# A change to a kernel

A Trainium2 kernel in raw Bass. Each change is traced through the code before it is run; then its result is given, and at the end why.

## The inputs

From the reference program:

~~~python
D_MODEL = 1024
BATCH = 1
SEQ = 1024
DEPTH = 1
CHUNK = 64
N_LEFT_CHUNKS = 8
BAND_CHUNKS = N_LEFT_CHUNKS + 1
BAND = BAND_CHUNKS * CHUNK
LEFT_PAD = N_LEFT_CHUNKS * CHUNK
MIX_WIDTH = D_MODEL
CONV_WIDTH = MIX_WIDTH // 2
ATTN_WIDTH = MIX_WIDTH - CONV_WIDTH
HEAD_DIM = 64
N_HEADS = ATTN_WIDTH // HEAD_DIM
CONV_GROUPS = 8
CONV_K = 3
REL_CLIP = 128
D_FF = -(-8 * D_MODEL // (3 * 256)) * 256
PROJ_WIDTH = 3 * CONV_WIDTH + 3 * ATTN_WIDTH
EPS = 1e-6
NEG_INF = -1e30
kernel_name = "hybrid_shortconv_chunkattn_sandwich_trunk"
_drawn_inputs = setup_inputs
def setup_inputs(seed: int = 0) -> dict:
    key = jax.random.key(seed)
    ks = jax.random.split(key, 14)
    f32 = jnp.float32
    def gain(k, n):
        return 1.0 + 0.1 * jax.random.normal(k, (DEPTH, n), f32)
    return {
        "x": jax.random.normal(ks[0], (BATCH, SEQ, D_MODEL), f32),
        "w_in": jax.random.normal(ks[1], (DEPTH, D_MODEL, PROJ_WIDTH), f32) * D_MODEL ** -0.5,
        "w_conv": jax.random.normal(ks[2], (DEPTH, CONV_WIDTH, CONV_K), f32) * CONV_K ** -0.5,
        "rel_bias": 0.5 * jax.random.normal(ks[3], (DEPTH, N_HEADS, 2 * REL_CLIP + 1), f32),
        "g_conv_out": gain(ks[4], CONV_WIDTH),
        "g_attn_out": gain(ks[5], ATTN_WIDTH),
        "w_out": jax.random.normal(ks[6], (DEPTH, MIX_WIDTH, D_MODEL), f32) * MIX_WIDTH ** -0.5,
        "g_pre_mix": gain(ks[7], D_MODEL),
        "g_post_mix": gain(ks[8], D_MODEL),
        "g_pre_ffn": gain(ks[9], D_MODEL),
        "g_post_ffn": gain(ks[10], D_MODEL),
        "w_ffn_in": jax.random.normal(ks[11], (DEPTH, D_MODEL, 2 * D_FF), f32) * D_MODEL ** -0.5,
        "w_ffn_out": jax.random.normal(ks[12], (DEPTH, D_FF, D_MODEL), f32) * D_FF ** -0.5,
    }
def setup_inputs(seed=0):
    import zlib
    import numpy as np
    out = dict(_drawn_inputs(seed))
    spreads = {}
    factors = {}
    for name, (base, spread) in spreads.items():
        noise = np.random.default_rng([zlib.crc32(name.encode()), seed]).standard_normal(out[name].shape)
        drawn = base * np.exp(spread * noise) if base else spread * noise
        out[name] = __import__('jax').numpy.asarray(drawn.astype(out[name].dtype))
    for name, factor in factors.items():
        out[name] = (out[name] * factor).astype(out[name].dtype)
    return out
~~~

## The kernel

This version passes the check below. Parts that the changes do not touch are left out, as marked.

~~~python
from contextlib import ExitStack, contextmanager
import concourse.bass as bass
from concourse import mybir
F32 = mybir.dt.float32
F32R = mybir.dt.float32r
I32 = mybir.dt.int32
ALU = mybir.AluOpType
ACT = mybir.ActivationFunctionType
P = 128
EPS = 1e-6
NEG = -1e30
class Chain:
    def __init__(self, engine, sem):
        self.engine, self.sem, self.count, self.base = engine, sem, 0, 0
    def __call__(self, instruction):
        instruction.then_inc(self.sem, 1)
        self.count += 1
        self.engine.wait_ge(self.sem, self.base + self.count)
    @contextmanager
    def loop(self, i, rounds, per_round):
        before = self.count
        self.base = i * per_round
        yield
        assert self.count - before == per_round, (self.count - before, per_round)
        self.base = 0
        self.count = before + rounds * per_round
# ... lines 27 to 39 left out
def trunk_layer(nc, x, w_in, w_conv, rel_bias, g_conv_out, g_attn_out, w_out, g_pre_mix, g_post_mix,
                g_pre_ffn, g_post_ffn, w_ffn_in, w_ffn_out, out):
    _, SEQ, D = x.shape
    _, CONV, TAPS = w_conv.shape
    _, HEADS, REL = rel_bias.shape
    ATTN = g_attn_out.shape[1]
    FF = w_ffn_out.shape[1]
    HD = ATTN // HEADS
    CLIP = (REL - 1) // 2
    CHUNK = 64
    LEFT = 8 * CHUNK
    NT = SEQ // P
    KT = D // P
    PAIRS = HEADS // 2
    UNITS = 2 * NT
    BAND = LEFT + P
    STEPS = UNITS + 2
    HALF = SEQ // 2
    NF = FF // P
    assert CONV // P == PAIRS and NT == 8 and KT == 8 and HD == 64 and D == SEQ == 1024 and NF == 22
    OUT0 = 6 * PAIRS
    PASSES = [(0, 1, 2), (3, 4, 5), (6, 7)]
    ROWS = [0, 1, 2, 4, 5, 6, 7, 3]
    FIN0 = OUT0 + len(PASSES) * KT
    FOUT0 = FIN0 + 2 * NF
    NOUT = len(PASSES) * KT
# ... lines 66 to 70 left out
    x2_d = nc.dram_tensor("x2_scratch", [SEQ, D], F32, kind="Internal").ap()
    ERW = BAND + P - 1
    ext_d = nc.dram_tensor("bias_scratch", [HEADS, ERW], F32, kind="Internal").ap()
    ctx = ExitStack()
    with ctx:
        def sb(name, shape, dt=F32):
            return ctx.enter_context(nc.sbuf_tensor(name, shape, dt))
        def sem(name):
            return ctx.enter_context(nc.semaphore(name))
        hT = sb("hT", [P, 2, KT, SEQ], F32R)
        ws = sb("ws", [P, 4, 2, D], F32R)
        raw = sb("raw", [P, 2, D])
        arena = sb("arena", [P, NF * SEQ])
        misc = sb("misc", [P, 4 * BAND])
        ident = sb("ident", [P, P])
        group = sb("group", [P, 2])
        params = sb("params", [P, PAIRS, 5])
        cur = sb("cur", [P, 5])
        nmax = sb("nmax", [P, 2])
        lsum = sb("lsum", [P, UNITS])
        osq = sb("osq", [P, UNITS])
        omax = sb("omax", [P, 1])
        o_raw = sb("o_raw", [P, NT, P])
        o_eps = sb("o_eps", [P, UNITS])
        ssq = sb("ssq", [P, 32])
        var = sb("var", [P, 16])
        rst = sb("rst", [P, 16])
        newt = sb("newt", [P, 16])
        newt_pool = sb("newt_pool", [P, 2, 16])
        var_pool = sb("var_pool", [P, 1])
        xrs = sb("xrs", [P, NT])
        yrs = sb("yrs", [P, NT])
        x2rs = sb("x2rs", [P, NT])
        crs = sb("crs", [P, 16])
        gate = sb("gate", [P, 1])
        sq_junk = sb("sq_junk", [P, HD])
        psum = ctx.enter_context(nc.psum_tensor("psum", [P, 4 * 1024], F32))
        PP = [psum[:, n * 1024:(n + 1) * 1024] for n in range(4)]
        def row(n, width=SEQ, at=0):
            return arena[:, n * SEQ + at:n * SEQ + at + width]
        yT = 0
        BIAS = 8
        QN, KN, VN, Q, K, V = 13, 14, 15, 16, 17, 18
        CV, CU, CR = 19, 20, 21
        cu = row(CU, SEQ + TAPS - 1)
        bias = arena[:, BIAS * SEQ:BIAS * SEQ + HEADS * BAND]
        s_sb = [misc[:, n * BAND:(n + 1) * BAND] for n in range(2)]
        pT = [misc[:, (2 + n) * BAND:(3 + n) * BAND] for n in range(2)]
        turned = misc[:, :].rearrange("p (h b) -> p h b", b=BAND)
        ext = row(CR, ERW)[0:HEADS, :]
        relb = row(CU, REL)[0:HEADS, :]
        JUNK = CV
        GPRE = VN
        YS, XS, GPM, GPF, H_O = (8, 9, 10), (11, 12, 17, 18), 13, 14, (15, 16)
        sil = [misc[:, n * SEQ:(n + 1) * SEQ] for n in range(2)]
        a3 = arena[:, :].rearrange("p (f s) -> p f s", s=SEQ)
        x2t = [a3[:, 2 * n:2 * n + 2, 0:HALF] for n in range(4)]
        yt = [a3[:, 8 + 2 * n:10 + 2 * n, 0:HALF] for n in range(4)]
        hflat = hT[:, :, :, :].rearrange("p a k s -> p (a k s)")
        def banks_for_h(n):
            if n < NT:
                return {5: (1536, 1024), 7: (2560, 1024)}.get(n, (1024 * (n % 4), 512) if n < 4 else (0, 512))
            return {0: (2048, 512), 1: (2048, 512), 2: (2048, 512), 3: (0, 512), 4: (1024, 512),
                    5: (512, 1024), 6: (2560, 1024), 7: (512, 1024)}[n - NT]
        def h_psum(n, half):
            at, step = banks_for_h(n)
            return psum[:, at + half * step:at + half * step + 512]
        def h_parts(part, n):
            at, step = banks_for_h(n)
            to = hT[:, part, :, n % NT * P:(n % NT + 1) * P]
            if step == 512:
                return [(psum[:, at:at + 1024].rearrange("p (k s) -> p k s", s=P), to)]
            return [(h_psum(n, half).rearrange("p (k s) -> p k s", s=P), to[:, 4 * half:4 * half + 4, :])
                    for half in range(2)]
        def split_ahead(c):
            if c < 2 * KT:
                return [c + 1]
            return [c + 1, c + 2] if c == 2 * KT else [c + 2] if c + 2 < NOUT else []
        def ffn_slot(g):
            return (2, 0, 1, 3)[g % 4]
        def mix_slot(c):
            return c % (4 if c // KT == 2 else 2)
        def a_slot(a, width, phase):
            if phase == "mix" and width <= 256:
                return tuple(ws[:, 3, a // 2, at:at + width] for at in (a % 2 * 512, a % 2 * 512 + 256))
            if phase == "mix":
                both = ws[:, 3, a, :]
            else:
                both = hflat[:, a * 1024:(a + 1) * 1024]
            return both[:, 0:width], both[:, 512:512 + width]
        x_landed = [sem(f"x_landed{n}") for n in range(NT)]
        gpre_landed = sem("gpre_landed")
        const_landed = sem("const_landed")
        rel_landed = sem("rel_landed")
        ext_stored = sem("ext_stored")
        bias_landed = sem("bias_landed")
        ext_ready = sem("ext_ready")
        consts_made = sem("consts_made")
        bias_turned = sem("bias_turned")
        bias_ready = sem("bias_ready")
        raw_landed = [sem(f"raw_landed{n}") for n in range(2)]
        w_hi = sem("w_hi")
        w_split = sem("w_split")
        chunk_used = sem("chunk_used")
        x_sq = sem("x_sq")
        x_rs = sem("x_rs")
        h_ready = sem("h_ready")
        hT_psum = sem("hT_psum")
        hT_hi = sem("hT_hi")
        hT_done = sem("hT_done")
        proj_free = sem("proj_free")
        vT_psum = sem("vT_psum")
        v_ready = sem("v_ready")
        qk_ready = sem("qk_ready")
        scores_psum = sem("scores_psum")
        biased = sem("biased")
        exp_done = sem("exp_done")
        pT_psum = sem("pT_psum")
# ... lines 189 to 231 left out
        def keys(u):
            i = u // 2
            first = max(0, i - LEFT // P)
            return first, (i - first + 1) * P
        CONV_AT = 13
        @block.sync
        def _(sp):
            def load(slot, src):
                sp.dma_start(raw[:, slot, :].rearrange("p (k n) -> p k n", k=KT) if len(src.shape) == 3
                             else raw[:, slot, :], src).then_inc(raw_landed[slot], 16)
            def free(g):
                sp.wait_ge(w_split, g - 1)
            def col(w, at):
                return w[:, :, bass.ds(at, P)]
            def load_x(i):
                sp.dma_start(row(XS[i % 4]), x_d[i * P:(i + 1) * P, :]).then_inc(xr_landed[i % 4], 16)
            X_AFTER = {16: 4, 18: 5, 19: 6, 23: 7}
# ... lines 249 to 259 left out
            with sp.Fori(0, PAIRS - 1) as t:
                for f, at in enumerate((o_hc, o_cg, o_q + P, o_bg, o_k + P, o_v + P)):
                    free(t * 6 + 3 + f)
                    load((3 + f) % 2, col(win_d, t * P + at))
            for f, at in enumerate((o_hc, o_cg, o_bg)):
                free(OUT0 - 3 + f)
                load((OUT0 - 3 + f) % 2, win_d[:, :, at + (PAIRS - 1) * P:at + PAIRS * P])
            for g in range(OUT0, FIN0):
                m = ROWS[(g - OUT0) % KT]
# ... lines 269 to 296 left out
        def _(pool):
            pool.dma_start(relb, rel_bias[0]).then_inc(rel_landed, 16)
            with nc.allow_non_contiguous_dma("a few small parameters"):
# ... lines 300 to 303 left out
                pool.dma_start(params[:, :, 4:5], g_attn_out[0].rearrange("(t p o) -> p t o", p=P, o=1)
                               ).then_inc(const_landed, 16)
            nc.gpsimd.memset(ident[:, :], 0.0).then_inc(consts_made, 1)
            pool.wait_ge(consts_made, 1)
            nc.gpsimd.affine_select(out=ident[:, :], in_=ident[:, :], compare_op=ALU.not_equal, fill=1.0,
                                    base=0, pattern=[[-1, P]], channel_multiplier=1).then_inc(consts_made, 1)
            pool.wait_ge(consts_made, 2)
# ... lines 311 to 325 left out
            def factors_to(y, v, n, done, value):
                rsqrt_steps(nc.gpsimd, chain, y, v, newt_pool[:, 0, 0:n], newt_pool[:, 1, 0:n],
                            lambda last: last.then_inc(done, 1))
                pool.wait_ge(done, value)
            def x_factors(first, end, value):
                pool.wait_ge(x_sq, end)
                v = crs[:, first:end]
                chain(nc.gpsimd.tensor_scalar(v, ssq[:, first:end], 1.0 / D, EPS, ALU.mult, ALU.add))
                factors_to(xrs[:, first:end], v, end - first, x_rs, value)
            x_factors(2, 4, 1)
            pool.wait_ge(ext_stored, 16)
# ... lines 337 to 350 left out
            pool.wait_ge(bias_ready, 1)
            nc.gpsimd.memset(b3[CHUNK:P, :, 0:CHUNK], NEG).then_inc(bias_ready, 1)
            def conv_norm_factors(t):
                pool.wait_ge(conv_var, t + 1)
                factors_to(crs[:, :], var[:, :], 16, conv_factors, t + 1)
            def o_norm_factors(t):
                pool.wait_ge(o_var, t + 1)
                factors_to(rst[:, :], o_eps[:, :], UNITS, o_rs, t + 1)
            for t in range(PAIRS - 1):
                conv_norm_factors(t)
                o_norm_factors(t)
            o_norm_factors(PAIRS - 1)
            conv_norm_factors(PAIRS - 1)
            def norm_factor(i, sums, factors, done):
                chain(nc.gpsimd.tensor_scalar(var_pool[:, :], sums[:, i:i + 1], 1.0 / D, EPS, ALU.mult, ALU.add))
                factors_to(factors[:, i:i + 1], var_pool[:, :], 1, done, i + 1)
            def y_factor(i):
                pool.wait_ge(y_sq, i + 1)
                norm_factor(i, ssq[:, 8:16], yrs, y_rs)
            def x2_factor(i):
                pool.wait_ge(x2_sq, i + 1)
                norm_factor(i, ssq[:, 16:24], x2rs, x2_rs)
            y, x2 = y_factor, x2_factor
            for step, i in ((y, 0), (y, 1), (x2, 0), (y, 2), (x2, 1), (x2, 2), (y, 3), (y, 4), (x2, 3),
                            (y, 5), (x2, 4), (x2, 5), (y, 6), (y, 7), (x2, 6), (x2, 7)):
                step(i)
            pool.wait_ge(act_done, NF)
            pool.dma_start(sil[0], g_post_ffn[0].partition_broadcast(P)).then_inc(gffn_landed, 16)
            for n in range(4):
                pool.wait_ge(x2_stored[n], 16 * (NT // 4))
            for hf in range(2):
                for n in range(4):
                    i = 4 * hf + n
                    if hf == 0:
                        pool.wait_ge(a_split, NOUT + NF)
                    else:
                        pool.wait_ge(out_ready, i - 3)
                    pool.dma_start(x2t[n], x2_d[i * P:(i + 1) * P, :].rearrange("p (a b) -> p a b", a=2)
                                   ).then_inc(x2_landed[n], 16)
                for n in range(4 if hf == 0 else 0):
                    i = 4 * hf + n
                    pool.wait_ge(out_ready, i + 1)
                    pool.dma_start(out_d[i * P:(i + 1) * P, :].rearrange("p (a b) -> p a b", a=2), yt[n]
                                   ).then_inc(out_stored[n], 16)
            for n in range(4):
                pool.wait_ge(out_stored[n], 16)
        @block.tensor
        def _(pe):
            mm = nc.tensor.matmul
            tr = nc.tensor.transpose
            def transpose_h(n, src):
                pe.wait_ge(h_ready, n + 1)
                for k in range(KT):
                    to = h_psum(n, k // 4)[:, k % 4 * P:(k % 4 + 1) * P]
                    last = tr(to, row(src)[:, k * P:(k + 1) * P], ident[:, :])
                last.then_inc(hT_psum, 1)
            def project(slot, k, pair, halves=(0, 1), signal=True):
                w = [ws[:, slot, part, k * P:(k + 1) * P] for part in range(2)]
                for wp, hp in ((0, 0), (0, 1), (1, 0)):
                    for half in halves:
                        last = mm(PP[pair][:, half * HALF:(half + 1) * HALF], w[wp],
                                  hT[:, hp, k, half * HALF:(half + 1) * HALF],
                                  start=(k == 0 and (wp, hp) == (0, 0)), stop=(k == KT - 1 and wp == 1))
                if k == KT - 1 and signal:
                    last.then_inc(chunk_used, 1)
                return last
            def scores(u):
                h, (first, n) = u % 2, keys(u)
                pair = PP[u % 3]
                for at in range(0, n, 512):
                    w = min(512, n - at)
                    last = mm(pair[:, at:at + w], row(Q, P, (u // 2) * P)[h * HD:(h + 1) * HD, :],
                              row(K, w, first * P + at)[h * HD:(h + 1) * HD, :], start=True, stop=True)
                last.then_inc(scores_psum, 1)
            def transpose_p(u):
                _, n = keys(u)
                for j in range(n // P):
                    last = tr(PP[u % 3][:, j * P:(j + 1) * P], s_sb[u % 2][:, j * P:(j + 1) * P], ident[:, :])
                last.then_inc(pT_psum, 1)
            def times_v(u):
                h, (first, n) = u % 2, keys(u)
                for j in range(n // P):
                    last = mm(PP[u % 3][:, 640:640 + HD], pT[u % 2][:, j * P:(j + 1) * P],
                              row(V, HD, (first + j) * P + h * HD), start=(j == 0), stop=(j == n // P - 1))
                last.then_inc(o_psum, 1)
            def step(t, s, groups, conv_at, post):
                mine = list(groups)
                def fill(n):
                    for _ in range(min(n, len(mine))):
                        f, k = mine.pop(0)
                        if k == 0:
                            pe.wait_ge(w_split, t * 6 + 4 + f)
                            pe.wait_ge(proj_free, t * 6 + 3 + f)
                        project((3 + f) % 2, k, 3)
                if s == 0:
                    pe.wait_ge(qk_ready, t * 2 + 2)
                if s < UNITS:
                    pe.wait_ge(unit_free, t * UNITS + 1 + max(0, s - 2))
                    if s == 2:
                        pe.wait_ge(v_ready, t * 2 + 2)
                    scores(s)
                if s == 0:
                    fill(1)
                    pe.wait_ge(proj_free, t * 6 + 3)
                    for i in range(NT):
                        last = tr(PP[2][:, i * P:(i + 1) * P], row(VN, P, i * P), ident[:, :])
                    last.then_inc(vT_psum, 1)
                if s == 1:
                    fill(1 if post else 2)
                elif len(mine) > 1 or s >= UNITS:
                    fill(2 if len(mine) == 2 and mine[-1][1] == KT - 1 else 1)
                if s >= 2:
                    pe.wait_ge(pT_act, t * UNITS + s - 1)
                    if s - 2 >= 8:
                        pe.wait_ge(pT_dve, t * 8 + s - 9)
                    bank = PP[(s - 2) % 3]
                    if s == conv_at:
                        pe.wait_ge(conv_sq, t + 1)
                        conv_stats(bank)
                    if conv_at and s in (conv_at + 2, conv_at + 3):
                        pe.wait_ge(conv_rs, t + 1)
                        conv_norms(bank, 4 * (s - conv_at - 2), 4)
                    times_v(s - 2)
                if s == 1:
                    pe.wait_ge(exp_done, t * UNITS + s)
                    transpose_p(s - 1)
                if post and s == 1:
                    pe.wait_ge(v_ready, t * 2 + 2)
                    transpose_o(t, 2)
                fill(8)
                if 2 <= s <= UNITS:
                    pe.wait_ge(exp_done, t * UNITS + s)
                    transpose_p(s - 1)
                if post and s == 1:
                    pe.wait_ge(oT_read, t)
            def transpose_o(t, pair):
                pe.wait_ge(o_ready, t)
                for i in range(NT):
                    last = tr(PP[pair][:, i * P:(i + 1) * P], row(CR, P, i * P), ident[:, :])
                last.then_inc(oT_psum, 1)
            def conv_stats(bank):
                for i in range(NT):
                    last = mm(bank[:, 2 * i:2 * i + 2], row(CU, P, i * P), group[:, :], start=True, stop=True)
                return last
            def conv_norms(bank, first, n):
                for b in range(n):
                    last = tr(bank[:, b * P:(b + 1) * P], row(CR, P, (first + b) * P), ident[:, :])
                return last
            def first_pair(f, half):
                if half == 0:
                    pe.wait_ge(w_split, f + 1)
                for k in range(KT):
                    project((2, 3, 0)[f], k, (3, 2, 1)[f], (half,), half == 1)
            pe.wait_ge(consts_made, 5)
            for n in range(4):
                transpose_h(n, n)
            pe.wait_ge(hT_done, 4)
            first_pair(0, 0)
            transpose_h(4, 4)
            transpose_h(5, 5)
            first_pair(1, 0)
            pe.wait_ge(hT_done, 6)
            transpose_h(6, 6)
            transpose_h(7, 7)
            first_pair(2, 0)
            pe.wait_ge(hT_done, NT)
            for f in range(3):
                first_pair(f, 1)
            full = [[(s // 3, k) for k in range(8) if k // 3 == s % 3] for s in range(STEPS)]
            late = full[0:3] + [[(1, 0), (1, 1)]] + [[(1, k)] for k in range(2, 8)] + [[(2, k)] for k in range(8)]
            for s in range(2):
                step(0, s, full[s], None, False)
            with pe.Fori(0, PAIRS - 1) as t:
                for s in range(2, STEPS):
                    step(t, s, full[s], CONV_AT, False)
                for s in range(2):
                    step(t + 1, s, full[s], None, True)
            for s in range(2, STEPS):
                step(PAIRS - 1, s, late[s], None, False)
            def out_pair(i):
                return i % 4 if i < 6 else i - 4
            def down(slot, a, tiles, pairs, width, phase, first, last_k, done, signal=True):
                hi, lo = a_slot(a, width, phase)
                for n, tile in enumerate(tiles):
                    pair = PP[pairs[n]]
                    if first:
                        first(n)
                    for part, (ap, wp) in enumerate(((hi, 0), (hi, 1), (lo, 0))):
                        for half in range(2):
                            last = mm(pair[:, half * 512:(half + 1) * 512], ap[:, tile * P:(tile + 1) * P],
                                      ws[:, slot, wp, half * 512:(half + 1) * 512],
                                      start=(first is not None and part == 0), stop=(last_k and part == 2))
                    if last_k and n < len(tiles) - 1:
                        last.then_inc(done, 1)
                if signal:
                    last.then_inc(chunk_used, 1)
                return last
            pe.wait_ge(unit_free, PAIRS * UNITS + 1)
            before = {13: 0, 14: 1, 15: 2, 22: 3, 23: 4}
            for c in range(len(PASSES) * KT):
                p, m = c // KT, c % KT
                tiles = PASSES[p]
                if c in before:
                    i = before[c]
                    pe.wait_ge(y_copied, 3 if i < 3 else 6)
                    if i in (1, 2):
                        pe.wait_ge(hT_done, NT + i)
                    transpose_h(NT + i, H_O[i % 2])
                if c == 2:
                    pe.wait_ge(proj_free, OUT0)
                    transpose_o(PAIRS, 3)
                if c == 3:
                    pe.wait_ge(oT_read, PAIRS)
                    pe.wait_ge(conv_sq, PAIRS)
                    conv_stats(PP[3]).then_inc(conv_stat, 1)
                if c == 6:
                    pe.wait_ge(conv_rs, PAIRS)
                    conv_norms(PP[3], 0, NT).then_inc(conv_norm, 1)
                pe.wait_ge(w_split, OUT0 + c + 1)
                pe.wait_ge(a_split, c + 1)
                def begin(n, p=p):
                    if p == 1 and n == 0:
                        pe.wait_ge(mix_done, 1)
                    if p == 1 and n >= 1:
                        pe.wait_ge(y_copied, n)
                    if p == 2 and n == 0:
                        pe.wait_ge(hT_done, NT + 3)
                    if p == 2 and n == 1:
                        pe.wait_ge(y_copied, 4)
                down((c + 2) % 3, mix_slot(c), range(len(tiles)), [out_pair(i) for i in tiles], len(tiles) * P, "mix",
                     begin if m == 0 else None, m == KT - 1, y_psum)
            def first_tiles(c, half):
                if half == 0:
                    pe.wait_ge(w_split, FIN0 + c + 1)
                for k in range(KT):
                    project(ffn_slot(c), k, c, (half,), half == 1)
            pe.wait_ge(hT_done, NT + 4)
            first_tiles(0, 0)
            pe.wait_ge(hT_done, NT + 5)
            transpose_h(NT + 5, H_O[1])
            first_tiles(1, 0)
            pe.wait_ge(y_copied, NT)
            first_tiles(2, 0)
            transpose_h(NT + 6, H_O[0])
            first_tiles(3, 0)
            pe.wait_ge(hT_done, NT + 6)
            transpose_h(NT + 7, H_O[1])
            pe.wait_ge(hT_done, 2 * NT)
            for c in range(4):
                first_tiles(c, 1)
            def ffn_in(j, par, last=False):
                pe.wait_ge(act_done, j - 1)
                for gu in range(2):
                    pe.wait_ge(w_split, j * 2 + FIN0 + gu + 1)
                    for k in range(KT):
                        done = project(ffn_slot(2 * par + gu), k, 2 * par + gu)
                        if last and gu == 1 and k < 4:
                            done.then_inc(hT_free, 1)
            with pe.Fori(1, NF // 2 - 1) as jj:
                for par in range(2):
                    ffn_in(jj * 2 + par, par)
            ffn_in(NF - 2, 0)
            ffn_in(NF - 1, 1, True)
            def ffn_out(g, c, hf, first, last_k):
                pe.wait_ge(w_split, g + 1)
                pe.wait_ge(a_split, g - FOUT0 + NOUT + 1)
                def begin(n):
                    if hf == 0:
                        pe.wait_ge(act_done, NF - 1 if n < 2 else NF)
                    else:
                        pe.wait_ge(f_copied, n + 1)
                down(ffn_slot(c), c % 4, range(4), range(4), 512, "ffn", begin if first else None, last_k, f_psum)
            for c in range(4):
                ffn_out(FOUT0 + c, c, 0, c == 0, False)
            with pe.Fori(1, 5) as r:
                for c in range(4):
                    ffn_out(r * 4 + FOUT0 + c, c, 0, False, False)
            for c in range(20, 28):
                hf = c // NF
                ffn_out(FOUT0 + c, c, hf, c % NF == 0, c % NF == NF - 1)
            with pe.Fori(0, 3) as r:
                for c in range(28, 32):
                    ffn_out(r * 4 + FOUT0 + c, c, 1, False, False)
            for n in range(4):
                for c in range(40, 44):
                    if n == 0:
                        pe.wait_ge(w_split, FOUT0 + c + 1)
                        pe.wait_ge(a_split, NOUT + c + 1)
                    last = down(ffn_slot(c), c % 4, (n,), (n,), 512, "ffn", None, c == 43, f_psum, False)
                last.then_inc(f_psum, 1)
        @block.scalar
        def _(act):
            go = nc.scalar.activation
            def high(g, slot, raw_slot, wait_used):
                act.wait_ge(raw_landed[raw_slot], (g // 2) * 16 + 16 if isinstance(g, int) else g)
                if wait_used is not None:
                    act.wait_ge(chunk_used, wait_used)
                go(ws[:, slot, 0, :], raw[:, raw_slot, :], ACT.Copy).then_inc(w_hi, 1)
            def high_r(landed, slot, raw_slot, wait_used):
                act.wait_ge(raw_landed[raw_slot], landed)
                act.wait_ge(chunk_used, wait_used)
                go(ws[:, slot, 0, :], raw[:, raw_slot, :], ACT.Copy).then_inc(w_hi, 1)
            last_junk = []
            def square(src, dst, acc, done):
                if last_junk:
                    act.wait_ge(*last_junk[-1])
                go(dst, src, ACT.Square, accum_out=acc).then_inc(done[0], 1)
                last_junk.append(done)
            def high_hT(n):
                act.wait_ge(hT_psum, n + 1)
                for src, dst in h_parts(0, n):
                    last = go(dst, src, ACT.Copy)
                last.then_inc(hT_hi, 1)
            def sq_x(n):
                act.wait_ge(x_landed[n], 16)
                square(row(n), row(JUNK), ssq[:, n:n + 1], (x_sq, n + 1))
# ... lines 667 to 724 left out
            def spread_conv(t):
                act.wait_ge(conv_factors, t + 1)
                go(row(CR).rearrange("p (g d) -> p g d", d=HD),
                   crs[:, :].rearrange("p (g o) -> p g o", o=1).broadcast_to([P, 16, HD]), ACT.Copy
                   ).then_inc(conv_rs, 1)
            def square_conv(t, chunks):
                act.wait_ge(proj_free, t * 6 + 3 + chunks)
                go(row(CU), row(CV), ACT.Square).then_inc(conv_sq, 1)
# ... lines 733 to 735 left out
            with act.Fori(0, PAIRS - 1) as t:
                for s in range(2, STEPS):
                    step(t, s, evac, splits, True)
                for s in range(2):
                    step(t + 1, s, evac, splits, False)
            def split_out(c):
                split_out_w(c)
                split_out_a(c)
            def split_out_w(c):
                g = OUT0 + c
                act.wait_ge(raw_landed[g % 2], (g // 2) * 16 + 16)
                act.wait_ge(chunk_used, g - 2)
                go(ws[:, (c + 2) % 3, 0, :], raw[:, g % 2, :], ACT.Copy).then_inc(w_hi, 1)
            def split_out_a(c):
                tiles = PASSES[c // KT]
                width = len(tiles) * P
                if c >= 2:
                    last = c - 2 if c <= 2 * KT else max(c - 4, 2 * KT - 2 + (c - 2 * KT) // 2)
                    act.wait_ge(chunk_used, OUT0 + last + 1)
                if c == 6:
                    act.wait_ge(oT_read, PAIRS)
                if c == 7:
                    act.wait_ge(mix_done, 1)
                hi, _ = a_slot(mix_slot(c), width, "mix")
                go(hi, row(yT + ROWS[c % KT], width, tiles[0] * P), ACT.Copy).then_inc(a_hi, 1)
# ... lines 761 to 767 left out
            def copy_y(i):
                done, value = {0: (y_psum, 1), 1: (y_psum, 2), 2: (chunk_used, OUT0 + KT),
                               3: (y_psum, 3), 4: (y_psum, 4), 5: (chunk_used, OUT0 + 2 * KT),
                               6: (y_psum, 5), 7: (chunk_used, OUT0 + 3 * KT)}[i]
                act.wait_ge(done, value)
                if i >= 3:
                    act.wait_ge(x2_ready, i - 2)
                pair = i % 4 if i < 6 else i - 4
                go(row(YS[i % 3]), PP[pair], ACT.Copy).then_inc(y_copied, 1)
            def sq_y(i):
                act.wait_ge(y_copied, i + 1)
                square(row(YS[i % 3]), row(JUNK), ssq[:, 8 + i:9 + i], (y_sq, i + 1))
            def sq_x2(i):
                act.wait_ge(x2_ready, i + 1)
                act.dma_start(x2_d[i * P:(i + 1) * P, :], row(XS[i % 4])).then_inc(x2_stored[i % 4], 16)
                square(row(XS[i % 4]), row(JUNK), ssq[:, 16 + i:17 + i], (x2_sq, i + 1))
# ... lines 784 to 789 left out
            for c in range(1, NOUT):
                for ahead in split_ahead(c):
                    split_out(ahead)
                if c == 4:
                    act.wait_ge(oT_psum, PAIRS)
                    spread_conv(PAIRS - 1)
                for task, i in tasks.get(c, ()):
                    task(i)
            high(FIN0, ffn_slot(0), 0, FIN0 - 2)
            high(FIN0 + 1, ffn_slot(1), 1, FIN0 - 1)
            copy_y(6), sq_y(6), copy_y(7), sq_y(7), high_hT(NT + 5)
            high(FIN0 + 2, ffn_slot(2), 0, FIN0)
            sq_x2(6)
            high(FIN0 + 3, ffn_slot(3), 1, FIN0)
            sq_x2(7), high_hT(NT + 6), high_hT(NT + 7)
            def ffn_in(j, landed, par, more=True):
                act.wait_ge(chunk_used, j * 2 + FIN0 + 1)
                if not isinstance(j, int) or j >= 2:
                    act.wait_ge(act_done, j - 1)
                go(sil[par], PP[2 * par], ACT.Silu).then_inc(silu_done, 1)
                if more:
                    for gu in range(2):
                        high_r(landed, ffn_slot(2 * par + gu), gu, j * 2 + FIN0 + 1 + gu)
            for j in range(2):
                ffn_in(j, (FIN0 // 2 + j + 2) * 16 + 16, j)
# ... lines 815 to 818 left out
            ffn_in(NF - 1, None, 1, False)
            def ffn_high(g, landed, c, hf, f, with_w=True):
                if isinstance(g, int) and g < FOUT0 + 4:
                    act.wait_ge(hT_free, c + 1)
                else:
                    act.wait_ge(chunk_used, g - 3)
                hi, _ = a_slot(c % 4, 512, "ffn")
                go(hi, arena[:, bass.ds(f * SEQ + hf * HALF, HALF)], ACT.Copy).then_inc(a_hi, 1)
                if with_w:
                    high_r(landed, ffn_slot(c + 2), c % 2, g - 1)
            def copy_f(n):
                act.wait_ge(*((f_psum, n + 1) if n < 3 else (chunk_used, FOUT0 + NF)))
                go(yt[n], PP[n].rearrange("p (a b) -> p a b", a=2), ACT.Copy).then_inc(f_copied, 1)
            def sq_f(i):
                if i < 4:
                    act.wait_ge(f_copied, i + 1)
                    square(yt[i], junk3, ssq[:, 24 + i:25 + i], (f_sq, i + 1))
                else:
                    act.wait_ge(f_psum, i)
                    square(PP[i - 4], sil[1], ssq[:, 24 + i:25 + i], (f_sq, i + 1))
            junk3 = sil[1].rearrange("p (a b) -> p a b", a=2)
            def landed_of(c):
                return ((FOUT0 + 2 + c) // 2) * 16 + 16
            for c in range(4):
                ffn_high(FOUT0 + c, landed_of(c), c, 0, c)
# ... lines 844 to 861 left out
        def _(dve):
            chain = Chain(dve, dve_seq)
            ts, tt, stt = nc.vector.tensor_scalar, nc.vector.tensor_tensor, nc.vector.scalar_tensor_tensor
            def rsqrt(dst, v, n):
                y, a = dst, newt[:, 0:n]
                chain(ts(y.bitcast(I32), v.bitcast(I32), -0.5, float(0x5F3759DF), ALU.mult, ALU.add))
                for _ in range(3):
                    chain(tt(a, y, y, ALU.mult))
                    chain(stt(a, a, -0.5, v, ALU.mult, ALU.mult))
                    chain(stt(y, a, 1.5, y, ALU.add, ALU.mult))
            def low(n_hi, slot, raw_slot):
                dve.wait_ge(w_hi, n_hi)
                tt(ws[:, slot, 1, :], raw[:, raw_slot, :], ws[:, slot, 0, :].bitcast(F32),
                   ALU.subtract).then_inc(w_split, 1)
            def low_hT(n):
                dve.wait_ge(hT_hi, n + 1)
                for (src, dst), (_, hi) in zip(h_parts(1, n), h_parts(0, n)):
                    last = tt(dst, src, hi.bitcast(F32), ALU.subtract)
                last.then_inc(hT_done, 1)
            dve.wait_ge(gpre_landed, 16)
            def norm_x(n):
                if n >= 2:
                    dve.wait_ge(x_rs, n // 2)
                stt(row(n), row(n), xrs[:, n:n + 1], row(GPRE), ALU.mult, ALU.mult).then_inc(h_ready, 1)
# ... lines 886 to 895 left out
            low(4, 1, 1)
            dve.wait_ge(hT_done, NT)
            dve.wait_ge(const_landed, 48)
            nc.vector.memset(gate[:, :], 0.0).then_inc(unit_free, 1)
# ... lines 900 to 905 left out
            def step(t, s, evac, taps, splits, conv_at, more, post):
# ... lines 907 to 933 left out
                if s >= 2:
# ... lines 935 to 939 left out
                    if conv_at and s in (conv_at + 2, conv_at + 3):
                        at = 512 * (s - conv_at - 2)
                        chain(stt(arena[:, bass.ds(t * SEQ + at, 512)], bank[:, 0:512], cur[:, 3:4],
                                  row(CV, 512, at), ALU.mult, ALU.mult))
                    nc.vector.tensor_copy(o_raw[:, u // 2, (u % 2) * HD:(u % 2 + 1) * HD],
                                          bank[:, 640:640 + HD]).then_inc(unit_free, 1)
                if s in evac and t is not last_pair:
                    read_chunk(t, evac[s])
                if s in taps:
                    n = taps.index(s)
                    if n == 0:
                        chain(ts(row(CV), cu[:, 0:SEQ], cur[:, 0:1], None, ALU.mult))
                    else:
                        chain(stt(row(CV), cu[:, n:n + SEQ], cur[:, n:n + 1], row(CV), ALU.mult, ALU.add))
                if t is last_pair:
                    if s in splits:
# ... lines 956 to 978 left out
            def split_in(t, f):
                g = 3 + f
                low(t * 6 + g + 1, g % 2, g % 2)
            def read_chunk(t, f):
                dve.wait_ge(chunk_used, t * 6 + 4 + f)
                if f == 1:
                    nc.vector.memset(cu[:, 0:TAPS - 1], 0.0)
                    tt(cu[:, TAPS - 1:TAPS - 1 + SEQ], PP[3], row(CV), ALU.mult).then_inc(proj_free, 1)
                    dve.wait_ge(proj_free, t * 6 + 3 + 2)
                else:
                    conv_out(t, f + 1)
            def conv_out(t, chunks):
                tt(row(CV), PP[3], row(CV), ALU.mult).then_inc(proj_free, 1)
                dve.wait_ge(proj_free, t * 6 + 3 + chunks)
            def o_norm(t):
                dve.wait_ge(o_sq, t * UNITS)
                tt(o_eps[:, :], o_eps[:, :], osq[:, :], ALU.add).then_inc(o_var, 1)
            def o_scale(t):
                dve.wait_ge(o_rs, t)
                if not isinstance(t, int):
                    dve.wait_ge(conv_rs, t)
                    dve.wait_ge(o_psum, t * UNITS)
                tt(row(CR).rearrange("p (u d) -> p u d", d=HD),
                   o_raw[:, :, :].rearrange("p i (h d) -> p (i h) d", h=2),
                   rst[:, :].rearrange("p (u o) -> p u o", o=1).broadcast_to([P, UNITS, HD]),
                   ALU.mult).then_inc(o_ready, 1)
                dve.wait_ge(o_ready, t)
            def o_finish(t, pair):
                dve.wait_ge(oT_psum, t)
                ts(arena[:, bass.ds((t + PAIRS - 1) * SEQ, SEQ)], pair, cur[:, 4:5], None, ALU.mult
                   ).then_inc(oT_read, 1)
                dve.wait_ge(oT_read, t)
            last_pair = PAIRS - 1
            def split_out(c):
                g = OUT0 + c
                low(g + 1, (c + 2) % 3, g % 2)
                split_out_a(c)
            def split_out_a(c):
                tiles = PASSES[c // KT]
                width = len(tiles) * P
                hi, lo = a_slot(mix_slot(c), width, "mix")
                dve.wait_ge(a_hi, c + 1)
                tt(lo, row(yT + ROWS[c % KT], width, tiles[0] * P), hi.bitcast(F32), ALU.subtract
                   ).then_inc(a_split, 1)
# ... lines 1023 to 1025 left out
            with dve.Fori(0, PAIRS - 1) as t, chain.loop(t, PAIRS - 1, 24):
                for s in range(2, STEPS):
                    step(t, s, *args, True, False)
                for s in range(2):
                    step(t + 1, s, *args, False, True)
            for s in range(2, STEPS):
                step(PAIRS - 1, s, {10: 1}, (12, 13, 14), {4: 2}, None, False, False)
# ... lines 1033 to 1036 left out
            def norm_y(i):
                dve.wait_ge(y_rs, i + 1)
                y, xs = row(YS[i % 3]), row(XS[i % 4])
                chain(stt(y, y, yrs[:, i:i + 1], row(GPM), ALU.mult, ALU.mult))
                dve.wait_ge(xr_landed[i % 4], 16 * (i // 4) + 16)
                tt(xs, y, xs, ALU.add).then_inc(x2_ready, 1)
            def norm_x2(i):
                dve.wait_ge(x2_rs, i + 1)
                if i >= 2:
                    dve.wait_ge(hT_psum, NT + i - 1)
                stt(row(H_O[i % 2]), row(XS[i % 4]), x2rs[:, i:i + 1], row(GPF), ALU.mult, ALU.mult
                    ).then_inc(h_ready, 1)
            def conv_last_stats(_):
                dve.wait_ge(conv_stat, 1)
                ts(var[:, :], PP[3][:, 0:16], 1.0 / HD, EPS, ALU.mult, ALU.add).then_inc(conv_var, 1)
            def conv_last(_):
                dve.wait_ge(conv_norm, 1)
                stt(row(PAIRS - 1), PP[3], cur[:, 3:4], row(CV), ALU.mult, ALU.mult).then_inc(mix_done, 1)
                dve.wait_ge(mix_done, 1)
            def attn_last(_):
                o_finish(PAIRS, PP[3])
# ... lines 1058 to 1063 left out
            for c in range(1, NOUT):
# ... lines 1065 to 1068 left out
                if c == KT:
                    dve.wait_ge(gmix_landed, 32)
                for task, i in tasks.get(c, ()):
                    task(i)
            low(FIN0 + 1, ffn_slot(0), 0)
            norm_x2(5)
            low(FIN0 + 2, ffn_slot(1), 1)
            norm_y(6)
            low_hT(NT + 5)
            low(FIN0 + 3, ffn_slot(2), 0)
            norm_x2(6), norm_y(7)
            low(FIN0 + 4, ffn_slot(3), 1)
            low_hT(NT + 6), norm_x2(7), low_hT(NT + 7)
            for n in range(4):
                dve.wait_ge(x2_stored[n], 16 * (NT // 4))
            def ffn_in(j, par, more=True):
                if more:
                    low(j * 2 + FIN0 + 5, ffn_slot(2 * par), 0)
                dve.wait_ge(silu_done, j + 1)
                dve.wait_ge(chunk_used, j * 2 + FIN0 + 2)
                tt(arena[:, bass.ds(j * SEQ, SEQ)], sil[par], PP[2 * par + 1], ALU.mult).then_inc(act_done, 1)
                if more:
                    low(j * 2 + FIN0 + 6, ffn_slot(2 * par + 1), 1)
            for j in range(2):
                ffn_in(j, j)
# ... lines 1094 to 1096 left out
            ffn_in(NF - 2, 0)
            def ffn_low(g, c, hf, f, with_w=True):
                hi, lo = a_slot(c % 4, 512, "ffn")
                dve.wait_ge(a_hi, g - FOUT0 + NOUT + 1)
                tt(lo, arena[:, bass.ds(f * SEQ + hf * HALF, HALF)], hi.bitcast(F32), ALU.subtract
                   ).then_inc(a_split, 1)
                if with_w:
                    low(g + 3, ffn_slot(c + 2), c % 2)
            def norm_f(i):
                n, hf = i % 4, i // 4
                dve.wait_ge(f_sq, i + 1)
                chain(ts(var[:, 0:1], ssq[:, 24 + i:25 + i], 1.0 / D, EPS, ALU.mult, ALU.add))
                rsqrt(rst[:, 0:1], var[:, 0:1], 1)
                if hf:
                    dve.wait_ge(out_stored[n], 16)
                y = PP[n].rearrange("p (a b) -> p a b", a=2) if hf else yt[n]
                chain(stt(yt[n], y, rst[:, 0:1], sil[0].rearrange("p (a b) -> p a b", a=2), ALU.mult, ALU.mult))
                dve.wait_ge(x2_landed[n], 16 * hf + 16)
                tt(yt[n], yt[n], x2t[n], ALU.add).then_inc(out_ready, 1)
# ... lines 1116 to 1118 left out
            ffn_in(NF - 1, 1, False)
            low(FOUT0 + 4, ffn_slot(3), 1)
            dve.wait_ge(act_done, NF)
            for c in range(2, 4):
# ... lines 1123 to 1139 left out
_INS = ["x", "w_in", "w_conv", "rel_bias", "g_conv_out", "g_attn_out", "w_out", "g_pre_mix", "g_post_mix",
        "g_pre_ffn", "g_post_ffn", "w_ffn_in", "w_ffn_out"]
def kernel(**inputs):
# ... lines 1143 to 1147 left out
    for name in _INS:
        a = np.ascontiguousarray(inputs[name])
        arrays[f"in_{name}"] = a
        args.append(nc.dram_tensor(f"in_{name}", a.shape, mybir.dt.from_np(a.dtype), kind="ExternalInput").ap())
    out = nc.dram_tensor("out_0", inputs["x"].shape, F32, kind="ExternalOutput").ap()
    trunk_layer(nc, *args, out)
    return run_bass_kernel_spmd(nc, [arrays], core_ids=[0]).results[0]["out_0"]
~~~

## The check

Each version is built for the chip and then run in the instruction-level simulator with its race detector on. The run must end, and the outputs must be finite and agree with the reference within bounds. A version can fail by a data race, a semaphore race, a deadlock, NaN or inf, wrong values, a read of memory that it has not written, or a refusal by the build. The simulator fills memory that was never written with NaN and refuses most reads of bytes that still belong to an earlier tile.

## Change 1, to the kernel above

~~~diff
--- before.py
+++ after.py
@@ -404,12 +404,11 @@
                     to = h_psum(n, k // 4)[:, k % 4 * P:(k % 4 + 1) * P]
                     last = tr(to, row(src)[:, k * P:(k + 1) * P], ident[:, :])
                 last.then_inc(hT_psum, 1)
-            def project(slot, k, pair, halves=(0, 1), signal=True):
+            def project(slot, k, pair, columns=((0, HALF), (HALF, SEQ)), signal=True):
                 w = [ws[:, slot, part, k * P:(k + 1) * P] for part in range(2)]
                 for wp, hp in ((0, 0), (0, 1), (1, 0)):
-                    for half in halves:
-                        last = mm(PP[pair][:, half * HALF:(half + 1) * HALF], w[wp],
-                                  hT[:, hp, k, half * HALF:(half + 1) * HALF],
+                    for at, end in columns:
+                        last = mm(PP[pair][:, at:end], w[wp], hT[:, hp, k, at:end],
                                   start=(k == 0 and (wp, hp) == (0, 0)), stop=(k == KT - 1 and wp == 1))
                 if k == KT - 1 and signal:
                     last.then_inc(chunk_used, 1)
@@ -496,26 +495,26 @@
                 for b in range(n):
                     last = tr(bank[:, b * P:(b + 1) * P], row(CR, P, (first + b) * P), ident[:, :])
                 return last
-            def first_pair(f, half):
-                if half == 0:
+            def first_pair(f, at, end):
+                if at == 0:
                     pe.wait_ge(w_split, f + 1)
                 for k in range(KT):
-                    project((2, 3, 0)[f], k, (3, 2, 1)[f], (half,), half == 1)
+                    project((2, 3, 0)[f], k, (3, 2, 1)[f], ((at, end),), end == SEQ)
             pe.wait_ge(consts_made, 5)
             for n in range(4):
                 transpose_h(n, n)
             pe.wait_ge(hT_done, 4)
-            first_pair(0, 0)
+            first_pair(0, 0, HALF)
             transpose_h(4, 4)
             transpose_h(5, 5)
-            first_pair(1, 0)
+            first_pair(1, 0, HALF)
             pe.wait_ge(hT_done, 6)
             transpose_h(6, 6)
             transpose_h(7, 7)
-            first_pair(2, 0)
+            first_pair(2, 0, HALF)
             pe.wait_ge(hT_done, NT)
             for f in range(3):
-                first_pair(f, 1)
+                first_pair(f, HALF, SEQ)
             full = [[(s // 3, k) for k in range(8) if k // 3 == s % 3] for s in range(STEPS)]
             late = full[0:3] + [[(1, 0), (1, 1)]] + [[(1, k)] for k in range(2, 8)] + [[(2, k)] for k in range(8)]
             for s in range(2):
@@ -579,25 +578,27 @@
                         pe.wait_ge(y_copied, 4)
                 down((c + 2) % 3, mix_slot(c), range(len(tiles)), [out_pair(i) for i in tiles], len(tiles) * P, "mix",
                      begin if m == 0 else None, m == KT - 1, y_psum)
-            def first_tiles(c, half):
-                if half == 0:
+            def first_tiles(c, at, end):
+                if at == 0:
                     pe.wait_ge(w_split, FIN0 + c + 1)
                 for k in range(KT):
-                    project(ffn_slot(c), k, c, (half,), half == 1)
+                    project(ffn_slot(c), k, c, ((at, end),), end == SEQ)
             pe.wait_ge(hT_done, NT + 4)
-            first_tiles(0, 0)
+            first_tiles(0, 0, HALF)
             pe.wait_ge(hT_done, NT + 5)
             transpose_h(NT + 5, H_O[1])
-            first_tiles(1, 0)
+            first_tiles(1, 0, HALF)
             pe.wait_ge(y_copied, NT)
-            first_tiles(2, 0)
+            first_tiles(2, 0, HALF)
             transpose_h(NT + 6, H_O[0])
-            first_tiles(3, 0)
+            first_tiles(3, 0, HALF)
             pe.wait_ge(hT_done, NT + 6)
             transpose_h(NT + 7, H_O[1])
+            first_tiles(0, HALF, 6 * P)
             pe.wait_ge(hT_done, 2 * NT)
-            for c in range(4):
-                first_tiles(c, 1)
+            first_tiles(0, 6 * P, SEQ)
+            for c in range(1, 4):
+                first_tiles(c, HALF, SEQ)
             def ffn_in(j, par, last=False):
                 pe.wait_ge(act_done, j - 1)
                 for gu in range(2):
~~~

### Trace

1. The hunks in order.
 - `project`: parameter `halves` becomes `columns`, a tuple of (at, end) column ranges. It touches the `PP[pair]` output slice and the `hT` moving slice.
 - `first_pair(f, half)` becomes `first_pair(f, at, end)`. It touches the wait on `w_split` and the signal on `chunk_used`, with seven call lines reworded.
 - `first_tiles(c, half)` becomes `first_tiles(c, at, end)`, with the same wait and signal. New call `first_tiles(0, HALF, 6 * P)` sits after `transpose_h(NT + 7, H_O[1])` and before `pe.wait_ge(hT_done, 2 * NT)`. After that wait come `first_tiles(0, 6 * P, SEQ)` and then c = 1..3 with (HALF, SEQ).

2. `project` with the default. `columns=((0, 512), (512, 1024))` gives the slices `PP[pair][:, 0:512]` and `PP[pair][:, 512:1024]`, with `hT[:, hp, k, ...]` over the same ranges. `half * HALF:(half + 1) * HALF` gave the same numbers for half 0 and 1. Callers on the default are `step`'s `project((3 + f) % 2, k, 3)` and `ffn_in`'s `project(ffn_slot(2 * par + gu), k, 2 * par + gu)`. Neither passes a fourth positional argument, so they emit the same matmuls.

3. `first_pair`. The old half 0 is now (0, 512): `at == 0` waits `w_split >= f + 1`, and `end == SEQ` is false, so there is no signal. The old half 1 is now (512, 1024): no wait, and a signal at k = 7. For f = 0, 1, 2 the pairs are 3, 2, 1 as before. `chunk_used` rises by 3 in total, as before, and the instruction stream of this part is identical.

4. Semaphore counts of `first_tiles`. For c = 0 the three ranges are (0, 512), (512, 768) and (768, 1024). Only the third has `end == SEQ`, so `chunk_used` rises once for c = 0. c = 1..3 each give one. The total is 4 and the order is c = 0 first, so `chunk_used >= j * 2 + FIN0 + 1` keeps its meaning in ScalarE's `ffn_in`. The weights for c = 0 were waited for in its (0, 512) call, and slot `ffn_slot(0)` = 2 stays in use until that signal. No count is off.

5. Does the early call read `hT` columns that are not made yet? Its moving operand covers columns 512 to 768, which are tiles 4 and 5, written by `low_hT(NT + 4)` and `low_hT(NT + 5)` and their high parts. `pe.wait_ge(hT_done, NT + 6)` stands two lines above, and the (n+1)-th increment belongs to index n, so NT + 6 covers index NT + 5. The read is ordered. Tiles 6 and 7 are read only after `hT_done >= 2 * NT`.

6. Do the start flags of two pieces in one bank spoil sums? `PP[0][:, 512:768]` and `PP[0][:, 768:1024]` share bank 1. The (512, 768) group runs k = 0..7 to its end before the (768, 1024) group sends its `start`. By the Trainium skill's PSUM page, a `first_mm` clears the bits of the bank but not the data, and the finished group takes no further matmul. The two matmuls at k = 0 of parts (0, 1) and (1, 0) follow with the bit set for their own columns. The sums hold in themselves.

7. What else lives in the output banks at that moment? `PP[0]` is `psum[:, 0:1024]`, so columns 512 to 768 of it are floats 512..767 of `psum`, within bank 1 (floats 512..1023). `banks_for_h(n)` for the second norm, by index n − NT: 5 gives (512, 1024), 6 gives (2560, 1024), 7 gives (512, 1024). `h_psum(n, half)` takes 512 floats at `at + half * step`. So:
 - NT + 5: floats 512..1023 (bank 1) and 1536..2047 (bank 3).
 - NT + 6: floats 2560..3071 (bank 5) and 3584..4095 (bank 7).
 - NT + 7: floats 512..1023 (bank 1) and 1536..2047 (bank 3).
 `transpose_h(NT + 7, H_O[1])` thus puts its k = 0..3 blocks into bank 1, floats 512..1023, and signals `hT_psum` to 2·NT on its last transpose.

8. Is the evacuation of those blocks waited for before the new matmuls? The consumers are `high_hT(NT + 7)` on ScalarE, which waits `hT_psum >= n + 1` = 16 and copies from `h_parts(0, n)`, and `low_hT(NT + 7)` on VectorE, which waits `hT_hi >= 16`, subtracts and raises `hT_done` to 16. Both read `psum[:, 512:1024]`. The only wait on TensorE that follows their reads is `pe.wait_ge(hT_done, 2 * NT)`, and it comes after the new call. Inside `first_tiles(0, 512, 768)` no wait is issued, since `at` is 512. The last wait before is `hT_done >= NT + 6`, met by the evacuation of index NT + 5, which freed bank 1 for the transposes but says nothing of index NT + 7.

9. Run by hand: TensorE finishes eight transposes, blocks k = 0..3 in floats 512..1023. It goes on at once to the k = 0 matmul with `start` true into floats 512..767. That overwrites transposed blocks k = 0 and k = 1 of tile 7 (128 floats each). ScalarE begins its copy only once the last transpose has signalled, so the 24 matmuls of the new call and the reads of ScalarE and VectorE in bank 1 have no order between them. On the chip the PSUM page calls two engines in one bank and quadrant a collision; here the very same bytes are involved too.

10. Remaining places, briefly. The passing order put nothing in bank 1 between `transpose_h(NT + 7)` and `hT_done >= 2 * NT`: the earlier `first_tiles(c, 0, HALF)` write banks 0, 2, 4 and 6. The wait for all of `hT_done` covered banks 1 and 3 for tile 7, and 5 and 7 for tile 6, besides the `hT` columns of tiles 6 and 7. A stall is not in view, since the new call waits on nothing. The 256-column matmul stays within one bank and is a legal width. Parts of `kernel`, `rsqrt_steps` and VectorE's `step` are not printed and do not bear on this.

11. Weighing: semaphore counts, `hT` reads and flags hold. The fault is the write by `first_tiles(0, HALF, 6 * P)` into bank 1 while the tile 7 transposes there await ScalarE and VectorE. No wait orders the pair on any schedule, so the race detector should meet it; clobbered tile 7 values would follow behind. Forecast: a data race in PSUM.

Verdict before the run: it fails with a data race (chance of passing: 2 in 100).

### Result

The version failed with a data race.

~~~text
PsumBankConflict: PSUM bank conflict (core 0): Activation READ(psum) and the earlier PE WRITE(psum) both use PSUM bank 1, partitions 0-31, and nothing orders them: the earlier instruction is PE instruction #2469 and engine Activation is only synchronized with PE instructions through #2464.
Prior Instruction I-2894 :  PE Matmult out=[dt.float32@psum_set+512:[[4096, 128], [1, 256]]] in=[dt.float32r@hT_set+9728:[[16384, 128], [1, 256]], dt.float32r@ws_set+4224:[[8192, 128], [1, 128]]] start_tensor_calc=False stop_tensor_calc=False tile_size=(128, 128) tile_position=(0, 0) 
Current Instruction I-4800 : ACT Activation wait:S[hT_psum]>=16 out=[dt.float32r@hT_set+896:[[16384, 128], [1024, 4], [1, 128]]] in=[dt.float32@psum_set+512:[[4096, 128], [1, 512]], 0, 1, 0] func=ActivationFunctionType.Copy 
~~~

## Trying a fix

Steps 8 and 9 found it: PE #2469 is a new matmul into `psum_set+512`, bank 1; Activation, synchronized through #2464, is `high_hT(NT + 7)`. A repair needs an early output bank free of tile 7: `PP[2]`'s bank 5, after `hT_done >= NT + 7`, without moving the transposes.

~~~diff
--- before.py
+++ after.py
@@ -595,9 +595,9 @@
             pe.wait_ge(hT_done, NT + 6)
             transpose_h(NT + 7, H_O[1])
-            first_tiles(0, HALF, 6 * P)
+            pe.wait_ge(hT_done, NT + 7)
+            first_tiles(2, HALF, 6 * P)
             pe.wait_ge(hT_done, 2 * NT)
-            first_tiles(0, 6 * P, SEQ)
-            for c in range(1, 4):
-                first_tiles(c, HALF, SEQ)
+            for c in range(4):
+                first_tiles(c, 6 * P if c == 2 else HALF, SEQ)
             def ffn_in(j, par, last=False):
                 pe.wait_ge(act_done, j - 1)
~~~

Tile 7 occupies banks 1 and 3. Bank 5 held tile 6, whose reads end before `hT_done` reaches NT + 7. VectorE raises that before `norm_x2(7)`, so the wait adds no cycle. Chunk 2's weights were awaited in its first half, and `chunk_used` still rises in order 0 to 3. The two groups in bank 5 do not interleave. The remaining risk is a later fault hidden by the first; it looks small. Chance of passing: 94 in 100.

The patched version passed the check.

The pass bears out the ordering in the simulator, though no chip ran the patched version. The patch cures the fault: the early eight-step sum now goes to a bank that tile 7 does not use. It keeps the early piece that the change introduced but moves it from chunk 0 to chunk 2. `PP[3]`'s bank 7, free at the same count, is another place: `first_tiles(3, HALF, 6 * P)`. By code order, `h_ready` for tile 7 already follows tile 6's evacuation, so the new wait is already met when TensorE reaches it. That it "adds no cycle" was not measured.

## Why change 1 failed

A TensorE write into a PSUM bank where another engine still has to read earlier results in the same quadrant must be ordered against those reads, whatever its input needs. The rule is in the message and in the Trainium skill's PSUM page. Before the change, `pe.wait_ge(hT_done, 2 * NT)` stood ahead of every second half in `first_tiles`. A chip would likely be harmed too (not run): blocks may be overwritten before they are read, and a TensorE write at the same time as a ScalarE read in one bank and quadrant collides.

The trace in hindsight. The forecast was right, by the true cause. Steps 7 to 9 decided it, and their counts hold.

Two slips. Step 1 says "with seven call lines reworded". Seven lines change in that hunk, of which four are `first_pair` calls and one is the `project` call. In step 8, "The last wait before is `hT_done >= NT + 6`" passes over `pe.wait_ge(h_ready, n + 1)` inside `transpose_h(NT + 7, H_O[1])`, which comes later. That wait does not cover the reads of tile 7's blocks, so the conclusion stands.

The result confirms the ScalarE side of step 9. The VectorE read by `low_hT(NT + 7)` is not named in the message, though the code leaves it unordered too; the patched version takes the write out of that bank and so removes both conflicts. Step 10 set the left-out lines aside, and the verdict did not rest on them.

To carry over. When part of a matmul group is moved ahead of a wait, map its output columns to PSUM banks and check that the remaining waits cover the evacuation of whatever was last written to those banks, besides the readiness of the input columns.
